# Reworked schedule of early weight-form conversions and of the form building in the last tiles of the FFN's fused down projection

A Trainium2 kernel in Tile, reviewed for correctness before it was run.

## The reference

~~~python
import math
import jax, jax.numpy as jnp
from jax import lax
import numpy as np
D_MODEL = 1024
BATCH = 1
SEQ = 256
DEPTH = 2
CONV_WIDTH = D_MODEL
CONV_K = 3
POOL_WIDTH = D_MODEL
POOL_GROUPS = 4
POOL_WINDOWS = (2, 4, 8, 16)
N_HEADS = 16
N_KV_HEADS = 4
HEAD_DIM = D_MODEL // N_HEADS
WINDOW = 128
BLOCK = 128
N_BUCKETS = 32
MAX_DISTANCE = 128
N_BRANCHES = 3
D_FF = -(-8 * D_MODEL // (3 * 256)) * 256
EPS = 1e-6
NEG_INF = -1e30
Q_WIDTH = N_HEADS * HEAD_DIM
KV_WIDTH = N_KV_HEADS * HEAD_DIM
IN_SIZES = (CONV_WIDTH, CONV_WIDTH, CONV_WIDTH, POOL_WIDTH, Q_WIDTH, KV_WIDTH, KV_WIDTH,
            D_MODEL, D_MODEL, D_MODEL)
IN_TOTAL = sum(IN_SIZES)
kernel_name = "hybrid_conv_pool_swa_encoder"
def rms_norm(x, g):
    xf = x.astype(jnp.float32)
    y = xf * lax.rsqrt(jnp.mean(xf * xf, axis=-1, keepdims=True) + EPS)
    return (y * g.astype(jnp.float32)).astype(x.dtype)
def split_points():
    pts, acc = [], 0
    for s in IN_SIZES[:-1]:
        acc += s
        pts.append(acc)
    return pts
def t5_bucket(rel):
    half = N_BUCKETS // 2
    max_exact = half // 2
    ret = jnp.where(rel > 0, half, 0)
    n = jnp.abs(rel)
    nf = jnp.maximum(n, 1).astype(jnp.float32)
    large = max_exact + (jnp.log(nf / max_exact) / math.log(MAX_DISTANCE / max_exact)
                         * (half - max_exact)).astype(jnp.int32)
    large = jnp.minimum(large, half - 1)
    return ret + jnp.where(n < max_exact, n, large)
def short_conv_mixer(b_gate, c_gate, xin, conv_w, w_out):
    u = c_gate * xin
    y = lax.conv_general_dilated(u, conv_w, window_strides=(1,),
                                 padding=[(CONV_K // 2, CONV_K // 2)],
                                 dimension_numbers=("NWC", "WIO", "NWC"),
                                 feature_group_count=u.shape[-1])
    return (b_gate * y) @ w_out
def multiscale_pool_mixer(u, w_pool, pool_scale):
    B, S, W = u.shape
    cg = W // POOL_GROUPS
    uf = u.astype(jnp.float32).reshape(B, S, POOL_GROUPS, cg)
    cs = jnp.pad(jnp.cumsum(uf, axis=1), ((0, 0), (1, 0), (0, 0), (0, 0)))
    t = jnp.arange(S)
    outs = []
    for gi, w in enumerate(POOL_WINDOWS):
        lo = jnp.maximum(t - w // 2, 0)
        hi = jnp.minimum(t + (w - 1 - w // 2), S - 1)
        csg = cs[:, :, gi]
        s = jnp.take(csg, hi + 1, axis=1) - jnp.take(csg, lo, axis=1)
        cnt = (hi - lo + 1).astype(jnp.float32)[None, :, None]
        outs.append(s / cnt - uf[:, :, gi])
    p = jnp.stack(outs, axis=2).astype(u.dtype)
    y = jnp.einsum("bsgc,gcd->bsgd", p, w_pool).reshape(B, S, W)
    return y * pool_scale
def windowed_gqa(q, k, v, rel_bias, sink):
    B, S, _ = q.shape
    nb = S // BLOCK
    G = N_HEADS // N_KV_HEADS
    qb = q.reshape(B, nb, BLOCK, N_KV_HEADS, G, HEAD_DIM)
    pad = ((0, 0), (BLOCK, BLOCK), (0, 0))
    kp = jnp.pad(k, pad).reshape(B, nb + 2, BLOCK, N_KV_HEADS, HEAD_DIM)
    vp = jnp.pad(v, pad).reshape(B, nb + 2, BLOCK, N_KV_HEADS, HEAD_DIM)
    kb = jnp.concatenate([kp[:, :-2], kp[:, 1:-1], kp[:, 2:]], axis=2)
    vb = jnp.concatenate([vp[:, :-2], vp[:, 1:-1], vp[:, 2:]], axis=2)
    scores = jnp.einsum("bnqhgd,bnkhd->bhgnqk", qb, kb,
                        preferred_element_type=jnp.float32) * (HEAD_DIM ** -0.5)
    qi = jnp.arange(BLOCK)[:, None]
    kj = jnp.arange(3 * BLOCK)[None, :]
    rel = kj - BLOCK - qi
    bias = rel_bias[t5_bucket(rel)].astype(jnp.float32)
    bias = jnp.transpose(bias, (2, 0, 1)).reshape(N_KV_HEADS, G, 1, BLOCK, 3 * BLOCK)
    kabs = jnp.arange(nb)[:, None, None] * BLOCK + kj[None] - BLOCK
    valid = (jnp.abs(rel)[None] <= WINDOW) & (kabs >= 0) & (kabs < S)
    scores = jnp.where(valid, scores + bias, NEG_INF)
    sink_l = sink.astype(jnp.float32).reshape(N_KV_HEADS, G, 1, 1, 1)
    m = jnp.maximum(jnp.max(scores, axis=-1, keepdims=True), sink_l)
    p = jnp.exp(scores - m)
    denom = jnp.sum(p, axis=-1, keepdims=True) + jnp.exp(sink_l - m)
    p = (p / denom).astype(v.dtype)
    out = jnp.einsum("bhgnqk,bnkhd->bnqhgd", p, vb)
    return out.reshape(B, S, N_HEADS * HEAD_DIM)
def hybrid_layer(x, w_in, conv_w, w_a_out, w_pool, pool_scale, w_attn_out, sink, w_o,
                 g_mix, g_ffn, w_gu, w_down, rel_bias):
    h = rms_norm(x, g_mix)
    proj = h @ w_in
    b_a, c_a, x_a, u_p, q, k, v, ga, gp, gt = jnp.split(proj, split_points(), axis=-1)
    y_a = short_conv_mixer(b_a, c_a, x_a, conv_w, w_a_out)
    y_p = multiscale_pool_mixer(u_p, w_pool, pool_scale)
    y_t = windowed_gqa(q, k, v, rel_bias, sink) @ w_attn_out
    merged = jax.nn.sigmoid(ga) * y_a + jax.nn.sigmoid(gp) * y_p + jax.nn.sigmoid(gt) * y_t
    x = x + merged @ w_o
    h2 = rms_norm(x, g_ffn)
    gate, up = jnp.split(h2 @ w_gu, [D_FF], axis=-1)
    return x + (jax.nn.silu(gate) * up) @ w_down
def setup_inputs(seed: int = 0) -> dict:
    key = jax.random.key(seed)
    ks = jax.random.split(key, 16)
    nrm = lambda k, shape, scale: jax.random.normal(k, shape, jnp.float32) * scale
    cg = POOL_WIDTH // POOL_GROUPS
    return {
        "x": nrm(ks[0], (BATCH, SEQ, D_MODEL), 1.0),
        "w_in": nrm(ks[1], (DEPTH, D_MODEL, IN_TOTAL), D_MODEL ** -0.5),
        "conv_w": nrm(ks[2], (DEPTH, CONV_K, 1, CONV_WIDTH), CONV_K ** -0.5),
        "w_a_out": nrm(ks[3], (DEPTH, CONV_WIDTH, D_MODEL), CONV_WIDTH ** -0.5),
        "w_pool": nrm(ks[4], (DEPTH, POOL_GROUPS, cg, cg), cg ** -0.5),
        "pool_scale": 1.0 + nrm(ks[5], (DEPTH, POOL_WIDTH), 0.02),
        "w_attn_out": nrm(ks[6], (DEPTH, Q_WIDTH, D_MODEL), Q_WIDTH ** -0.5),
        "attn_sink": nrm(ks[7], (DEPTH, N_HEADS), 0.5),
        "w_o": nrm(ks[8], (DEPTH, D_MODEL, D_MODEL), D_MODEL ** -0.5),
        "g_mix": 1.0 + nrm(ks[9], (DEPTH, D_MODEL), 0.02),
        "g_ffn": 1.0 + nrm(ks[10], (DEPTH, D_MODEL), 0.02),
        "w_gu": nrm(ks[11], (DEPTH, D_MODEL, 2 * D_FF), D_MODEL ** -0.5),
        "w_down": nrm(ks[12], (DEPTH, D_FF, D_MODEL), D_FF ** -0.5),
        "rel_bias": nrm(ks[13], (N_BUCKETS, N_HEADS), 0.5),
        "g_final": 1.0 + nrm(ks[14], (D_MODEL,), 0.02),
    }
def reference(x, w_in, conv_w, w_a_out, w_pool, pool_scale, w_attn_out, attn_sink, w_o,
              g_mix, g_ffn, w_gu, w_down, rel_bias, g_final):
    for layer in range(DEPTH):
        x = hybrid_layer(x, w_in[layer], conv_w[layer], w_a_out[layer], w_pool[layer],
                         pool_scale[layer], w_attn_out[layer], attn_sink[layer], w_o[layer],
                         g_mix[layer], g_ffn[layer], w_gu[layer], w_down[layer], rel_bias)
    return rms_norm(x, g_final)
_drawn_inputs = setup_inputs
def setup_inputs(seed=0):
    import zlib
    import numpy as np
    out = dict(_drawn_inputs(seed))
    spreads = {}
    factors = {'pool_scale': 4.452,
     'attn_sink': 64.0,
     'g_ffn': 3.131,
     'g_final': 23.736,
     'rel_bias': 3.221}
    for name, (base, spread) in spreads.items():
        noise = np.random.default_rng([zlib.crc32(name.encode()), seed]).standard_normal(out[name].shape)
        drawn = base * np.exp(spread * noise) if base else spread * noise
        out[name] = __import__('jax').numpy.asarray(drawn.astype(out[name].dtype))
    for name, factor in factors.items():
        out[name] = (out[name] * factor).astype(out[name].dtype)
    return out
~~~

## The kernel before

This version passed the check below.

Parts that the change does not touch are left out, as marked.

~~~python
import numpy as np
from contextlib import ExitStack
import concourse.bass as bass
import concourse.tile as tile
from concourse import mybir
from concourse._compat import with_exitstack
F32 = mybir.dt.float32
F32R = mybir.dt.float32r
AF = mybir.ActivationFunctionType
ALU = mybir.AluOpType
PSUM = bass.MemoryType.PSUM
DRAM = bass.MemoryType.DRAM
P = 128
D = 1024
T = 256
L = 2
KT = D // P
FT = 22
NQ = FT // 2
EPS = 1e-6
NEG = -1e30
CB, CC, CX, CU, CQ, CK, CV, CGA, CGP, CGT = 0, 8, 16, 24, 32, 40, 42, 44, 52, 60
CT = 16
HT = 8
HEADS = []
for _t in range(8):
    _p, _g = _t // 4, _t % 4
    HEADS += [4 * (2 * _p) + _g, 4 * (2 * _p + 1) + _g]
PRODUCTS = ((1, "A", 0), (3, "A", 1), (2, "B", 0), (5, "C", 0), (7, "C", 1), (6, "D", 0), (4, "D", 1))
SLOT0 = 5
HALVES = ((0, 1, 2), (3, 4, 5, 6))
def slots():
    todo = [(k, h) for k in range(NQ - 1) for h in HALVES]
    out = {}
    for n in range(SLOT0, FT):
        k, h = todo.pop(0)
        out[n] = [(k, i) for i in h]
    out[FT] = [(k, i) for k, h in todo for i in h]
    return out
SLOTS = slots()
def plan_layer():
    out = []
    def inner(mat, ns, nk=KT):
        for n in ns:
            for k in range(nk):
                out.append((mat, k, n))
    def outer(mat, ns, nk=KT):
        for k in range(nk):
            for n in ns:
                out.append((mat, k, n))
    outer("in", (CK, CK + 1, CV, CV + 1))
    for q in range(2):
        inner("in", [CQ + 4 * q + j for j in range(4)])
    inner("in", [CGA + n for n in range(8)])
    for n in range(8):
        inner("in", (CC + n, CX + n, CB + n))
    inner("in", (CU, CU + 1))
    inner("a", range(8))
    for n in range(8):
        inner("in", (CGP + n, CGT + n))
        if n % 2 == 1 and n < 7:
            inner("in", (CU + n + 1, CU + n + 2))
        inner("t", (n,))
        out.extend(("pool", k, n) for k in range(2))
        if n >= 2:
            out.extend(("o", n - 2, m) for m in range(8))
    for j in range(4):
        out.extend(("o", k, m) for k in (6, 7) for m in (2 * j, 2 * j + 1))
    def down(products):
        out.extend((PRODUCTS[i][1], k) for k, i in products if PRODUCTS[i][2] == 0)
    for q in range(NQ):
        ns = (2 * q, 2 * q + 1, FT + 2 * q, FT + 2 * q + 1)
        if q == 0:
            outer("gu", ns)
        elif q == 1:
            inner("gu", ns)
        else:
            for j in range(2):
                inner("gu", ns[j::2])
                down(SLOTS.get(2 * q + j, ()))
    down(SLOTS[FT])
    out.extend(("down", 2 * NQ - 2 + k, n) for k in range(2) for n in range(8))
    return out
def plan_all():
    chunks, jobs, where = [], [], {}
    pos, cur = 0, []
    for l in range(L):
        for key in plan_layer():
            if len(key) == 3:
                if len(cur) % HT == 0:
                    if not cur:
                        chunks.append(cur)
                    jobs.append((len(chunks) - 1, len(cur) // HT, pos))
                cur.append((l,) + key)
                if len(cur) == CT:
                    cur = []
                pos += 1
            else:
                assert not cur
                f, q = key
                if f == "A":
                    where[l, q] = len(chunks)
                    chunks.append((l, q))
                jobs.append((where[l, q], f, pos))
                pos += 2 if f == "B" else 4
    return chunks, jobs
CHUNKS, JOBS = plan_all()
NCH = len(CHUNKS)
FIRST = {}
for _c, _f, _p in JOBS:
    FIRST.setdefault(_c, _p)
@with_exitstack
def trunk(ctx, tc, wst, xT, chp, sinkb, rb, invc, gfin, ident_d, out):
    nc = tc.nc
    V, S, G, PE = nc.vector, nc.scalar, nc.gpsimd, nc.tensor
    const = ctx.enter_context(tc.tile_pool(name="const", bufs=1))
    dpool = ctx.enter_context(tc.tile_pool(name="dram", bufs=1, space=DRAM))
    wp = ctx.enter_context(tc.tile_pool(name="wp", bufs=3))
    act = ctx.enter_context(tc.tile_pool(name="act", bufs=1))
    tmp = ctx.enter_context(tc.tile_pool(name="tmp", bufs=2))
    psA = ctx.enter_context(tc.tile_pool(name="psA", bufs=4, space=PSUM))
    psB = ctx.enter_context(tc.tile_pool(name="psB", bufs=4, space=PSUM))
    uid = [0]
    def nm(s):
        uid[0] += 1
        return f"{s}{uid[0]}"
    raws, his, los, sums_ = {}, {}, {}, {}
    state = {"use": 0, "blk": 0, "dma": 0, "cv": 0, "ahead": 3 * HT}
    def dma_chunk(c):
        raw = wp.tile([P, CT * P], F32, name=f"raw{c}", tag="raw", bufs=3)
        if c < 2:
            for a, b, xa, xb in (((0, 4, 0, 1), (4, 8, 1, 2), (8, 16, 2, 4)), ((0, 8, 4, 6), (8, 16, 6, 8)))[c]:
                nc.sync.dma_start(raw[:, a * P:b * P], wst[c, :, a * P:b * P])
                nc.sync.dma_start(x[:, xa:xb], xT[:, xa:xb])
                if c == a == 0:
                    nc.sync.dma_start(ch, chp)
        else:
            nc.sync.dma_start(raw, wst[c])
            if isinstance(CHUNKS[c], tuple):
                t2 = act.tile([P, 4, T], F32, name=f"sumb{c}", tag="ya", bufs=4).rearrange("p a t -> p (a t)")
                nc.sync.dma_start(t2[:, 512:], wst[c, :, 1024:1536])
                sums_[c] = (None, t2)
        raws[c] = raw
    def convert(i):
        c, f, _ = JOBS[i]
        raw = raws[c]
        n = HT * P // 2 if f == "B" else HT * P
        if f in ("A", "B"):
            src = raw[:, 0:n] if f == "A" else raw[:, 2 * n:3 * n]
        elif f in ("C", "D"):
            src = sums_[c][f == "D"]
        else:
            src = raw[:, f * n:(f + 1) * n]
        if f in ("A", "C", "D"):
            hi, lo = (act.tile([P, 4, T], F32R, name=f"{k}{i}", tag="p" if f == "D" else "xz",
                               bufs=2 if f == "D" else 4).rearrange("p a t -> p (a t)") for k in ("hi", "lo"))
        elif f == "B":
            t = tmp.tile([P, HT * P], F32R, name=f"hl{i}", tag="bias", bufs=2)
            hi, lo = t[:, 0:n], t[:, n:2 * n]
        else:
            hi = wp.tile([P, HT * P], F32R, name=f"hi{i}", tag="hi", bufs=HB)
            lo = wp.tile([P, HT * P], F32R, name=f"lo{i}", tag="lo", bufs=HB)
        for a, b in (((0, 512), (512, 1024)) if i == 0 else ((0, n),)):
            S.activation(hi[:, a:b], src[:, a:b], AF.Copy)
            V.tensor_tensor(lo[:, a:b], src[:, a:b], hi[:, a:b].bitcast(F32), op=ALU.subtract)
        his[i], los[i] = hi, lo
        if f == "A":
            n //= 2
            t = act.tile([P, 4, T], F32, name=f"sum{c}", tag="ya", bufs=4).rearrange("p a t -> p (a t)")
            b12 = raw[:, 3 * n:4 * n].unsqueeze(1).to_broadcast([P, 2, n])
            V.tensor_tensor(t.rearrange("p (a n) -> p a n", a=2),
                            raw[:, 0:2 * n].rearrange("p (a n) -> p a n", a=2), b12, op=ALU.add)
            t2 = sums_[c][1]
            V.tensor_tensor(t2[:, 0:n], t[:, 0:n], raw[:, n:2 * n], op=ALU.add)
            G.dma_start(t2[:, n:], t2[:, 0:n], accum_op=ALU.add)
            sums_[c] = (t, t2)
    def advance(pos, ahead=3 * HT):
        while state["dma"] < NCH and FIRST[state["dma"]] <= pos + 3 * CT - 1:
            dma_chunk(state["dma"])
            state["dma"] += 1
        while state["cv"] < len(JOBS) and JOBS[state["cv"]][2] <= pos + ahead:
            if state["cv"] not in his:
                convert(state["cv"])
            state["cv"] += 1
    def take(key):
        if state["blk"] == 0:
            advance(JOBS[state["use"]][2], state["ahead"])
        c, h, _ = JOBS[state["use"]]
        i, j = state["use"], state["blk"]
        assert CHUNKS[c][h * HT + j] == key, (CHUNKS[c][h * HT + j], key)
        state["blk"] = (j + 1) % HT
        state["use"] += state["blk"] == 0
        return his[i][:, j * P:(j + 1) * P], los[i][:, j * P:(j + 1) * P]
    def take_rows(l, k, n):
        i = state["use"]
        for m in range(4):
            h, lo = take((l, "down", k, n + m))
        j = n * P
        return his[i][:, j:j + 512], los[i][:, j:j + 512]
    def take_forms(l, q, fs):
        out = []
        for f in fs:
            i = state["use"]
            advance(JOBS[i][2], state["ahead"])
            assert CHUNKS[JOBS[i][0]] == (l, q) and JOBS[i][1] == f and state["blk"] == 0
            state["use"] += 1
            for j in range(1 if f == "B" else 2):
                out.append((his[i][:, j * 512:(j + 1) * 512], los[i][:, j * 512:(j + 1) * 512]))
        return out
# ... lines 210 to 217 left out
    warm = const.tile([P, T], F32R, name="warm")
    V.memset(warm.bitcast(F32), 0.0)
    epst = const.tile([P, 1], F32, name="epst")
    V.memset(epst, EPS)
    pre0 = const.tile([P, 1], F32, name="pre0")
    S.activation(pre0, epst, AF.Sqrt)
    wps = psA.tile([P, 2 * T], F32, name="wps", tag="A")
    for _ in range(WARM):
        PE.matmul(wps[:, :T], warm[:, :P], warm, start=True, stop=True)
    x = act.tile([P, KT, T], F32, name="x")
    ch = const.tile([P, L, 6, KT], F32, name="ch")
# ... lines 229 to 232 left out
    rbt = const.tile([16, 32], F32, name="rbt")
    G.dma_start(rbt, rb)
    ones = const.tile([P, 1], F32, name="ones")
    V.memset(ones, 1.0)
    ident = const.tile([P, P], F32, name="ident")
    G.dma_start(ident, ident_d)
    ident2 = const.tile([P, 3 * P], F32R, name="ident2")
    G.memset(ident2.bitcast(F32), 0.0)
    G.tensor_copy(ident2[:, P:2 * P], ident)
    sk = const.tile([P, L, 16], F32, name="sk")
    G.dma_start(sk, sinkb)
    inv = const.tile([P, 4, 2, 8], F32, name="inv")
    G.dma_start(inv, invc)
    kk = [[act.tile([P, T], F32R, name=f"kk{v}{i}") for i in range(2)] for v in range(4)]
    for v in range(4):
        V.memset(kk[v][1].bitcast(F32), 0.0)
    ups = [act.tile([P, T + 16], F32, name=f"up{i}") for i in range(2)]
    for u in ups:
        V.memset(u, 0.0)
    vt = [act.tile([P, 2, 4, 64], F32R, name=f"vt{kt}") for kt in range(2)]
    stab = dpool.tile([16, 512], F32, name="stab")
    def build_bias():
        st = tmp.tile([16, 512], F32, name="st", tag="t2", bufs=8)
# ... lines 256 to 262 left out
    def load_bias(t):
        b = tmp.tile([P, HT * P], F32, name=nm("bias"), tag="bias", bufs=2)
# ... lines 265 to 271 left out
    def pair(pool, tag, bufs, name):
        t = pool.tile([P, 2, T], F32R, name=nm(name), tag=tag, bufs=bufs)
        return t[:, 0, :], t[:, 1, :]
    def xg_tiles(l, gi, j, st):
        for k in (2 * j, 2 * j + 1):
            g = ch[:, l, gi, k:k + 1]
            if k % 2 == 0:
                xgt = act.tile([P, 4, T], F32R, name=nm("xg"), tag="xz", bufs=4)
            h, lo = xgt[:, k % 2 * 2], xgt[:, k % 2 * 2 + 1]
            if j < XJ:
                V.tensor_scalar(h, x[:, k], g, None, op0=ALU.mult)
            else:
                S.activation(h, x[:, k], AF.Copy, scale=g)
            V.scalar_tensor_tensor(lo, x[:, k], g, h.bitcast(F32), op0=ALU.mult, op1=ALU.subtract)
            st["xg"].append((h, lo))
    def squares(j, st):
        sq = tmp.tile([P, 2, T], F32, name=nm("sq"), tag="t2", bufs=8)
        S.activation(sq, x[:, 2 * j:2 * j + 2], AF.Square)
        if j == 0:
            st["acc"] = sq
        else:
            G.tensor_tensor(st["acc"], st["acc"], sq, op=ALU.add)
        if j == 3:
            s1 = tmp.tile([P, T], F32, name=nm("s1"), tag="t1", bufs=T1)
            st["add"] = G.tensor_tensor(s1, st["acc"][:, 0], st["acc"][:, 1], op=ALU.add)
            st["sum"] = s1
    def preload(func, src, **kw):
        d = tmp.tile([P, 1], F32, name=nm("pre"), tag="pre", bufs=2)
# ... lines 300 to 306 left out
    def norm_stats(st, func):
        ps = psA.tile([P, 2 * T], F32, name=nm("ps"), tag="A")
        for tb in range(2):
            PE.matmul(ps[:, tb:tb + 1], st["sum"][:, tb * P:(tb + 1) * P], ones, start=True, stop=True)
        q = tmp.tile([P, 8], F32, name=nm("nq"), tag="nq", bufs=2)
# ... lines 312 to 315 left out
        rr = tmp.tile([P, 4], F32R, name=nm("rr"), tag="nr", bufs=2)
# ... lines 317 to 319 left out
    def norm_rows(st):
# ... lines 321 to 325 left out
        r = tmp.tile([P, T], F32, name=nm("r"), tag="rbc", bufs=2)
        S.activation(r, ps[:, T:], AF.Copy)
        st["r"] = r
    def make_h(l, gi, st):
        hs = []
        for k in range(KT):
            f = tmp.tile([P, T], F32, name=nm("hf"), tag="t1", bufs=T1)
# ... lines 333 to 342 left out
    def newB(name="b"):
        return psB.tile([P, 2 * T], F32, name=nm(name), tag="B")
    def newA(name="a"):
        return psA.tile([P, 2 * T], F32, name=nm(name), tag="A")
# ... lines 347 to 356 left out
    def att_scores(l, t, qs, st):
        bias = st["bias"].pop(t)
        ss = []
        for b in range(2):
# ... lines 361 to 366 left out
            s = tmp.tile([P, 2, T], F32, name=nm("s"), tag="t2", bufs=8)
            sm = tmp.tile([P, 10], F32, name=nm("sm"), tag="sm", bufs=6)
# ... lines 369 to 382 left out
    def att_transpose(t, st):
        ss = st["s"].pop(t)
        pts = []
        for kt in range(2):
# ... lines 387 to 390 left out
            ph = tmp.tile([P, 2 * T], F32R, name=nm("ph"), tag="t2", bufs=8)
            pl = tmp.tile([P, 2 * T], F32R, name=nm("pl"), tag="t2", bufs=8)
# ... lines 393 to 395 left out
    def att_pv(t, st):
# ... lines 397 to 404 left out
        if t % 2 == 0:
            st["aot"] = act.tile([P, 4, T], F32R, name=nm("ao"), tag="q", bufs=5)
# ... lines 407 to 414 left out
    def t1(name):
        return tmp.tile([P, T], F32, name=nm(name), tag="t1", bufs=T1)
    def mixer(l, st):
# ... lines 418 to 441 left out
        for qd in range(2):
# ... lines 443 to 451 left out
            for b in range(2):
                f = tmp.tile([P, 2, T], F32, name=nm("qf"), tag="t2", bufs=8)
                qt = act.tile([P, 4, T], F32R, name=nm("q"), tag="q", bufs=5)
# ... lines 455 to 474 left out
        def tick():
            for f, t in reversed(steps.pop(clock[0], [])):
                if f is att_scores:
                    f(l, t, qs, ast)
                    if t + 2 < 8:
                        ast["bias"][t + 2] = load_bias(t + 2)
                else:
                    f(t, ast)
            clock[0] += 1
        zs, yas, gas = [], [], []
        for n in range(8):
# ... lines 486 to 489 left out
            if n % 2 == 1:
                if n % 4 == 1:
                    gat = act.tile([P, 4, T], F32, name=nm("ga"), tag="ya", bufs=4)
# ... lines 493 to 497 left out
        for n in range(8):
# ... lines 499 to 512 left out
            if n % 2 == 0:
                zt = act.tile([P, 4, T], F32R, name=nm("z"), tag="xz", bufs=4)
# ... lines 515 to 517 left out
        def pool_mixer(n, bank, j):
            u = ups[n % 2]
            S.activation(u[:, 8:8 + T], bank[:, half(j)], AF.Copy)
            g = n // 2
            w = T + 16
            s = tmp.tile([P, w], F32, name=nm("ps2"), tag="pw", bufs=3)
            V.tensor_tensor(s[:, 1:w], u[:, 0:w - 1], u[:, 1:w], op=ALU.add)
            lo_, hi_ = 1, w
            for d in (1, 2, 4)[:g]:
                s2 = tmp.tile([P, w], F32, name=nm("ps2"), tag="pw", bufs=3)
                lo_, hi_ = lo_ + d, hi_ - d
                V.tensor_tensor(s2[:, lo_:hi_], s[:, lo_ - d:hi_ - d], s[:, lo_ + d:hi_ + d], op=ALU.add)
                s = s2
            e = bass.AP(tensor=s.tensor, offset=s.offset + 8, ap=[list(s.ap[0]), [T - 8, 2], [1, 8]])
            V.tensor_tensor(e, e, inv[:, g], op=ALU.mult)
            pf = t1("pf")
            V.scalar_tensor_tensor(pf, s[:, 8:8 + T], 1.0 / POOLW[g], u[:, 8:8 + T], op0=ALU.mult, op1=ALU.subtract)
            if n % 2 == 0:
                ppt[0] = act.tile([P, 4, T], F32R, name=nm("pp"), tag="p", bufs=2)
            ph, pl = ppt[0][:, n % 2 * 2], ppt[0][:, n % 2 * 2 + 1]
            split(ph, pl, pf)
            pps[n] = (ph, pl)
        pps, ppt = {}, [None]
        acc = None
        ms = {}
        def wo(k, ms_=range(8)):
            for m in ms_:
                mm3(acc[m // 2][:, half(m % 2)], (l, "o", k, m), ms[k][0], ms[k][1],
                    start=(k == 0 and m % 2 == 0), stop=(k == 7), skip=True)
        def pool_group(n):
            bu = newB()
            for j in range(2):
                ntile(l, "in", CU + n + j, hs, bu[:, half(j)])
                if n == 0:
                    tick()
            for j in range(2):
                pool_mixer(n + j, bu, j)
        pool_group(0)
        for n in range(8):
            if n % 2 == 0:
                b0 = newB()
            ntile(l, "a", n, zs, b0[:, half(n % 2)])
            tick()
            if n % 2 == 1:
                if n % 4 == 1:
                    yat = act.tile([P, 4, T], F32, name=nm("ya"), tag="ya", bufs=4)
                ya = yat[:, n % 4 - 1:n % 4 + 1]
                S.activation(ya, v2(b0), AF.Copy)
                yas += [ya[:, 0], ya[:, 1]]
        for n in range(8):
            b0, b1 = newB(), newB()
            bp, bt = b1[:, half(0)], b1[:, half(1)]
            sa = t1("sga")
            S.activation(sa, gas[n], AF.Sigmoid)
            V.tensor_tensor(sa, sa, yas[n], op=ALU.mult)
            ntile(l, "in", CGP + n, hs, b0[:, half(0)])
            ntile(l, "in", CGT + n, hs, b0[:, half(1)])
            sg = tmp.tile([P, 2, T], F32, name=nm("sg"), tag="t2", bufs=8)
            S.activation(sg, v2(b0), AF.Sigmoid)
            if n == 7:
                preload(AF.Sqrt, sg[:, 0, 0:1])
            if n == 0:
                while steps:
                    tick()
                acc = [newA("wo") for _ in range(4)]
            if n % 2 == 1 and n < 7:
                pool_group(n + 1)
            ntile(l, "t", n, [ast["ao"][t] for t in range(8)], bt)
            ntile(l, "pool", n, [pps[2 * (n // 2)], pps[2 * (n // 2) + 1]], bp, nk=2)
            mf = t1("mf")
            V.scalar_tensor_tensor(mf, bp, ch[:, l, 5, n:n + 1], sg[:, 0], op0=ALU.mult, op1=ALU.mult)
            V.tensor_tensor(sg[:, 1], sg[:, 1], bt, op=ALU.mult)
            V.tensor_tensor(mf, mf, sa, op=ALU.add)
            V.tensor_tensor(mf, mf, sg[:, 1], op=ALU.add)
            if n % 2 == 0:
                mt = act.tile([P, 4, T], F32R, name=nm("m"), tag="xz", bufs=4)
            mh, ml = mt[:, n % 2 * 2], mt[:, n % 2 * 2 + 1]
            split(mh, ml, mf)
            ms[n] = (mh, ml)
            if n >= 2:
                wo(n - 2)
        for j in range(4):
            wo(6, (2 * j, 2 * j + 1))
            wo(7, (2 * j, 2 * j + 1))
        return acc
    def add_x(acc, j):
        V.tensor_tensor(x[:, 2 * j:2 * j + 2], x[:, 2 * j:2 * j + 2], v2(acc[j]), op=ALU.add)
    def ffn(l, st):
        last = l == L - 1
        xg = st["xg"]
        M, fh = {}, {}
        hs = None
        def forms(q, F):
            F2 = newF()
            V.tensor_tensor(F2[:, 0], F[:, 1], F[:, 3], op=ALU.subtract)
            V.tensor_tensor(F2[:, 1], F2[:, 0], F[:, 0], op=ALU.subtract)
            V.tensor_tensor(F2[:, 2], F[:, 0], F[:, 1], op=ALU.subtract)
            V.tensor_tensor(F2[:, 3], F[:, 2], F2[:, 1], op=ALU.add)
            h = act.tile([P, 8, P], F32R, name=nm("fh"), tag="q", bufs=5)
            lo = act.tile([P, 8, P], F32R, name=nm("fl"), tag="q", bufs=5)
            split(h[:, 0:4], lo[:, 0:4], F)
            split(h[:, 4:8], lo[:, 4:8], F2)
            fh[q] = (h, lo)
        def prod(q, i, w):
            h, lo = fh[q]
            a = FORM[i]
            bank = M[i]
            first = q == 0 and not (last and i in (2, 3, 4, 5))
            PE.matmul(bank, h[:, a], w[0], start=first, stop=False, skip_group_check=True)
            PE.matmul(bank, h[:, a], w[1], start=False, stop=False, skip_group_check=True)
            PE.matmul(bank, lo[:, a], w[0], start=False, stop=(q == NQ - 2), skip_group_check=True)
        w, fs, waiting, emitted = {}, [], [], set()
        def next_forms():
            if waiting and (waiting[0][0] < 2 or (waiting[0][0] - 2, 6) in emitted):
                forms(*waiting.pop(0))
        def down(q, i):
            m, f, h = PRODUCTS[i]
            if h == 0:
                w[f] = take_forms(l, q, f)
            prod(q, m, w[f][h])
        def newF():
            return tmp.tile([P, 4, P], F32, name=nm("F"), tag="t2", bufs=8)
        def gu(n, xs, dst):
            ntile(l, "gu", n, xs, dst)
        for q in range(2):
            ns = (2 * q, 2 * q + 1, FT + 2 * q, FT + 2 * q + 1)
            if q == 0:
                b0, b1 = quad_outer(l, "gu", ns, xg, newB)
                norm_stats(st, AF.Silu)
                nxt = [newB(), newB()]
                gu(2, xg, nxt[0][:, half(0)])
                with tc.issue_after(last_mm[0].ins):
                    norm_rows(st)
            else:
                b0, b1 = nxt
                for i in range(1, 4):
                    gu(ns[i], xg, nxt[i // 2][:, half(i % 2)])
            s = tmp.tile([P, 2, T], F32, name=nm("fs"), tag="t2", bufs=8)
            gs = tmp.tile([P, 2, T], F32, name=nm("gs"), tag="t2", bufs=8)
            V.tensor_tensor(gs, v2(b0), bc2(st["r"]), op=ALU.mult)
            S.activation(s, gs, AF.Silu)
            V.tensor_tensor(s, s, bc2(st["r"]), op=ALU.mult)
            F = newF()
            V.tensor_tensor(F.rearrange("p a t -> p (a t)"), s.rearrange("p j t -> p (j t)"), b1, op=ALU.mult)
            waiting.append((q, F))
            if q == 0:
                hs = make_h(l, 1, st)
                if last:
                    d = tmp.tile([P, 4, P], F32, name=nm("xd"), tag="t2", bufs=8)
                    V.tensor_tensor(d, x[:, 4:8, 0:P], x[:, 4:8, P:T], op=ALU.subtract)
        for i in (1, 2, 3, 5):
            M[i] = newA(f"m{i}")
        G_ = newB("gu")
        for i in (7, 6, 4):
            M[i] = newB(f"m{i}")
        def mult():
            s, u, F, j = fs.pop()
            V.tensor_tensor(F[:, 2 * j:2 * j + 2].rearrange("p a t -> p (a t)"), s, u, op=ALU.mult)
        def tile_end(n):
            use = state["use"]
            advance(JOBS[use][2], -1)
            state["ahead"] = 0
            count = [sum(PRODUCTS[i][2] == 0 for _, i in SLOTS.get(m, ())) for m in (n, n + 1)]
            if n < FT - 1:
                todo = list(range(use, use + count[0] + 2 + count[1] + 2))
                if n == FT - 2:
                    todo = list(range(use, use + count[0] + 2 + count[1] + 2))
            else:
                todo = list(range(use, use + count[0] + count[1] + 2))
            todo = [i for i in todo if i not in his]
            kinds = [JOBS[i][1] for i in todo]
            if "D" in kinds and 0 in kinds:
                d = todo.pop(kinds.index("D"))
                todo.insert([JOBS[i][1] for i in todo].index(1), d)
            for x, i in enumerate(todo):
                convert(i)
                if x == 0:
                    mult()
                    next_forms()
        region = None
        for q in range(2, NQ):
            F = newF()
            for j in range(2):
                n = 2 * q + j
                if n == SLOT0:
                    region = tc.manual_schedule(engines=MANUAL)
                    region.__enter__()
                g_, u_ = G_[:, half(0)], G_[:, half(1)]
                gu(n, hs, g_)
                gu(FT + n, hs, u_)
                if last and n == 4:
                    for i, src in ((2, x[:, 0:4, 0:P]), (5, x[:, 4:8, P:T]), (4, x[:, 0:4, P:T]), (3, d)):
                        for k in range(4):
                            PE.matmul(M[i][:, k * P:(k + 1) * P], src[:, k], ident, start=(k == 0), stop=False,
                                      is_transpose=True, skip_group_check=True)
                s = t1("fs")
                S.activation(s, g_, AF.Silu)
                u = t1("fu")
                S.activation(u, u_, AF.Copy)
                fs.append((s, u, F, j))
                if n >= SLOT0:
                    tile_end(n)
                else:
                    mult()
                    next_forms()
                if n == FT - 1:
                    h, lo = (act.tile([P, 4, P], F32R, name=nm("fx"), tag="h", bufs=8) for _ in range(2))
                    split(h, lo, F)
                    fh[q] = (h, lo)
                    preload(AF.Sqrt, s[:, 0:1], scale=0.0, bias=epst)
                elif j == 1:
                    waiting.append((q, F))
                for k, i in SLOTS.get(n, ()):
                    down(k, i)
                    emitted.add((k, i))
                if n == FT - 1:
                    assert not waiting
        for k, i in SLOTS[FT]:
            down(k, i)
        region.__exit__(None, None, None)
        state["ahead"] = 3 * HT
        if last:
            g = act.tile([P, 4, T], F32, name="gf", tag="ya", bufs=4).rearrange("p a t -> p (a t)")
            G.dma_start(g, gfin)
            gf.extend((g[:, 0:512], g[:, 512:]))
        q = NQ - 1
        rows = [[take_rows(l, 2 * q + k, 4 * hh) for hh in range(2)] for k in range(2)]
        h, lo = fh[q]
        def c_tile(i):
            if last:
                return act.tile([P, 512], F32, name=f"xn{i}", tag="h", bufs=8)
            return tmp.tile([P, 512], F32, name=nm("c"), tag="t2", bufs=8)
        def tt(dst, a, b, op):
            V.tensor_tensor(dst, a, b, op=op)
            return dst
        def plain(tb, hh, bank, start):
            for k in range(2):
                a = 2 * k + tb
                wh, wl = rows[k][hh]
                PE.matmul(bank, h[:, a], wh, start=(start and k == 0), stop=False, skip_group_check=True)
                PE.matmul(bank, h[:, a], wl, start=False, stop=False, skip_group_check=True)
                PE.matmul(bank, lo[:, a], wh, start=False, stop=(k == 1), skip_group_check=True)
        u1, u2, u3, v = (tmp.tile([P, 512], F32, name=nm("u"), tag="t2", bufs=8) for _ in range(4))
        S.activation(u1, M[1], AF.Copy)
        tt(u2, u1, M[6], ALU.add)
        tt(u3, u2, M[7], ALU.add)
        tt(v, M[5], u2, ALU.subtract)
        tt(u2, M[5], u3, ALU.subtract)
        parts = {(0, 0): (u1, M[2]), (1, 0): (u3, M[4]), (0, 1): (v, M[3]), (1, 1): (u2, G_)}
        C = {}
        for tb, hh in ((0, 1), (0, 0), (1, 1), (1, 0)) if last else ((0, 0), (1, 0), (0, 1), (1, 1)):
            a, bank = parts[tb, hh]
            plain(tb, hh, bank, bank is G_)
            if last and (tb, hh) == (1, 0):
                C[tb, hh] = (a, bank)
            else:
                C[tb, hh] = tt(c_tile(2 * tb + hh), a, bank, ALU.add)
        if last:
            return C
        acc = []
        for j in range(4):
            ps = newB("xt")
            for tb in range(2):
                for i in range(2):
                    c = 2 * (j % 2) + i
                    PE.transpose(ps[:, i * T + tb * P:i * T + (tb + 1) * P], C[tb, j // 2][:, c * P:(c + 1) * P], ident)
            acc.append(ps)
        return acc
    def xn_tile(i):
        return act.tile([P, 512], F32, name=f"xn{i}", tag="h", bufs=8)
    gf = []
    st = {"xg": []}
    for j in range(4):
        convert(j)
        xg_tiles(0, 0, j, st)
    state["cv"] = 4
    for j in range(4):
        squares(j, st)
    with tc.issue_after(st["add"].ins):
        build_bias()
    for l in range(L):
        acc = mixer(l, st)
        st = {"xg": []}
        for j in range(4):
            add_x(acc, j)
            xg_tiles(l, 1, j, st)
            squares(j, st)
        acc = ffn(l, st)
        st = {"xg": []}
        if l < L - 1:
            for j in range(4):
                add_x(acc, j)
                xg_tiles(l + 1, 0, j, st)
                squares(j, st)
        else:
            fms = [tmp.tile([P, 8], F32, name=nm("fm"), tag="sm", bufs=6) for _ in range(2)]
            def sums(tb):
                fm = fms[tb]
                for hh in (1, 0):
                    if tb == 1 and hh == 0:
                        y = xn_tile(2)
                        last_add[0] = V.tensor_tensor(y, acc[1, 0][0], acc[1, 0][1], op=ALU.add)
                    else:
                        y = acc[tb, hh]
                    xn[2 * tb + hh] = y
                    dump = tmp.tile([P, 512], F32, name=nm("dump"), tag="t2", bufs=8)
                    S.activation(dump, y, AF.Square, accum_out=fm[:, hh:hh + 1])
                    if hh == 1:
                        V.tensor_scalar(fm[:, 2:3], fm[:, 1:2], 1.0 / D, EPS, op0=ALU.mult, op1=ALU.add)
                        G.tensor_tensor(y, y, gf[hh], op=ALU.mult)
            def rstd(tb):
                fm = fms[tb]
                S.activation(fm[:, 3:4], fm[:, 0:1], AF.Sqrt, bias=fm[:, 2:3], scale=1.0 / D)
                V.scalar_tensor_tensor(fm[:, 4:5], fm[:, 0:1], 1.0 / D, fm[:, 2:3], op0=ALU.mult, op1=ALU.add)
                V.reciprocal(fm[:, 5:6], fm[:, 3:4])
                V.scalar_tensor_tensor(fm[:, 6:7], fm[:, 4:5], fm[:, 5:6], fm[:, 5:6], op0=ALU.mult, op1=ALU.mult)
                V.tensor_scalar(fm[:, 7:8], fm[:, 6:7], -0.5, 1.5, op0=ALU.mult, op1=ALU.add)
                V.tensor_tensor(fm[:, 5:6], fm[:, 5:6], fm[:, 7:8], op=ALU.mult)
            def store(tb, hh):
                y, r = xn[2 * tb + hh], fms[tb][:, 5:6]
                if hh == 1:
                    S.activation(y, y, AF.Copy, scale=r)
                else:
                    V.scalar_tensor_tensor(y, y, r, gf[hh], op0=ALU.mult, op1=ALU.mult)
                nc.sync.dma_start(out[tb * P:(tb + 1) * P, hh * 512:(hh + 1) * 512], y)
            last_add = [None]
            xn = [None] * 4
            sums(0)
            rstd(0)
            sums(1)
            with tc.issue_after(last_add[0].ins):
                store(0, 0)
            rstd(1)
            store(0, 1)
            store(1, 0)
            store(1, 1)
    assert state["use"] == len(JOBS)
FORM = {1: 0, 2: 2, 3: 7, 4: 3, 5: 4, 6: 5, 7: 6}
HB = 5
MANUAL = {mybir.EngineType.PE, mybir.EngineType.Activation, mybir.EngineType.DVE}
T1 = 8
HEAD_SCALE = 0.125
WARM = 21
MH = 1
XJ = 1
POOLW = (2, 4, 8, 16)
RANGES = ((8, 11), (12, 15), (16, 22), (23, 31), (32, 45), (46, 63), (64, 90), (91, 128))
SC0, SCD, TRD, PVD = 4, 4.3, 4, 6
def _constants():
    invc = np.zeros((P, 4, 2, 8), np.float32)
    t = np.arange(T)
    for g, w in enumerate(POOLW):
        cnt = np.minimum(t + (w - 1 - w // 2), T - 1) - np.maximum(t - w // 2, 0) + 1
        r = (w / cnt).astype(np.float32)
        invc[:, g, 0], invc[:, g, 1] = r[:8], r[-8:]
    return invc
def kernel(**inputs):
    import concourse.bacc as _bacc
    from concourse.bass_utils import run_bass_kernel_spmd as _run
    a = {k: np.asarray(v) for k, v in inputs.items()}
    perm = np.concatenate([np.arange(h * 64, h * 64 + 64) for h in HEADS])
    cols = np.arange(8704)
    cols[4096:5120] = 4096 + perm
    wst = np.empty((NCH, P, CT, P), a["w_in"].dtype)
    mats = [{"in": a["w_in"][l][:, cols], "a": a["w_a_out"][l], "t": a["w_attn_out"][l][perm], "o": a["w_o"][l],
             "gu": a["w_gu"][l], "down": a["w_down"][l]} for l in range(L)]
    for c, chunk in enumerate(CHUNKS):
        if isinstance(chunk, tuple):
            l, q = chunk
            w = a["w_down"][l][2 * q * P:2 * (q + 1) * P].reshape(2, P, 2, 512)
            wst[c] = np.stack([w[0, :, 0], w[1, :, 1], w[1, :, 0], w[0, :, 1]], 1).reshape(P, CT, P)
            continue
        for i, (l, mat, k, n) in enumerate(chunk):
            if mat == "pool":
                blk = a["w_pool"][l][n // 2, k * P:(k + 1) * P, (n % 2) * P:(n % 2 + 1) * P]
            else:
                blk = mats[l][mat][k * P:(k + 1) * P, n * P:(n + 1) * P]
            wst[c, :, i] = blk
# ... lines 896 to 910 left out
    aps = {k: nc.dram_tensor(k, v.shape, mybir.dt.from_np(v.dtype), kind="ExternalInput").ap()
           for k, v in arrays.items()}
    out = nc.dram_tensor("out", (T, D), F32, kind="ExternalOutput").ap()
# ... lines 914 to 919 left out
~~~

## The change

The last two FFN tiles convert a burst of weight forms for the products left over after the main loop. The change picks which two of the trailing jobs are converted at tile `FT - 2` through `LAST = (0, 2)`, so the A form of the last product group, from which its C and D sums are derived, is ready earlier. It also builds the activation forms of that group directly after the products of slot 20, instead of inside the next tile's conversions. The aim is to spread ScalarE and VectorE work so that TensorE waits less at the end of the FFN.

~~~diff
--- before.py
+++ after.py
@@ -27,8 +27,9 @@
     _p, _g = _t // 4, _t % 4
     HEADS += [4 * (2 * _p) + _g, 4 * (2 * _p + 1) + _g]
 PRODUCTS = ((1, "A", 0), (3, "A", 1), (2, "B", 0), (5, "C", 0), (7, "C", 1), (6, "D", 0), (4, "D", 1))
 SLOT0 = 5
+LAST = (0, 2)
 HALVES = ((0, 1, 2), (3, 4, 5, 6))
 def slots():
     todo = [(k, h) for k in range(NQ - 1) for h in HALVES]
     out = {}
@@ -677,14 +678,16 @@
             use = state["use"]
             advance(JOBS[use][2], -1)
             state["ahead"] = 0
             count = [sum(PRODUCTS[i][2] == 0 for _, i in SLOTS.get(m, ())) for m in (n, n + 1)]
-            if n < FT - 1:
-                todo = list(range(use, use + count[0] + 2 + count[1] + 2))
+            todo = list(range(use, use + count[0] + 2 + count[1] + 2))
+            if n >= FT - 2:
+                s0 = use + count[0] + (2 + count[1] if n == FT - 2 else 0)
+                todo = list(range(use, s0))
                 if n == FT - 2:
-                    todo = list(range(use, use + count[0] + 2 + count[1] + 2))
-            else:
-                todo = list(range(use, use + count[0] + count[1] + 2))
+                    todo += [s0 + x for x in LAST]
+                else:
+                    todo += range(s0, s0 + count[1] + 2)
             todo = [i for i in todo if i not in his]
             kinds = [JOBS[i][1] for i in todo]
             if "D" in kinds and 0 in kinds:
                 d = todo.pop(kinds.index("D"))
@@ -729,8 +732,10 @@
                     waiting.append((q, F))
                 for k, i in SLOTS.get(n, ()):
                     down(k, i)
                     emitted.add((k, i))
+                if n == FT - 2:
+                    next_forms()
                 if n == FT - 1:
                     assert not waiting
         for k, i in SLOTS[FT]:
             down(k, i)
~~~

## The check

The check is the build for the chip, then a run in the instruction-level simulator with its race detector on. The run must end, and the outputs must be finite and agree with the reference within bounds. The ways it can end:

A. it passes
B. a data race: two accesses to the same memory (SBUF, PSUM or DRAM) that nothing orders, a PSUM bank conflict among them
C. a semaphore race: a wait that different increments can meet, or an increment or clear that is not ordered with a wait and can change what the wait sees
D. deadlock or hang: instructions wait on each other for ever, whether the build finds the cycle, the simulator stops, or the run times out
E. NaN or inf turns up in an output or on the way
F. wrong values: finite, but they differ from the reference by more than the check allows
G. a read of memory that was never written or still holds another tile's data, or an access out of bounds
H. the build refuses the kernel: no space, an operand or instruction that the hardware rules do not allow, or a check of the builder such as low-precision accumulation
I. the chip stops the program with an error

## The review, before the run

**Job order.** `slots()` has 20 halves and hands one to each of n = 5..21. `SLOTS[20]` is therefore (7, second half), `SLOTS[21]` is (8, first half), and `SLOTS[22]` holds (8, second), (9, first), (9, second). As jobs, slot 20 is C7 D7, slot 21 is A8 B8, and slot 22 is C8 D8 A9 B9 C9 D9. The two plain "down" jobs, with kinds 0 and 1, follow.

**Tile 20.** `s0 = use + 2 + 2 + 2` is C8, so `LAST` selects C8 and A9. The unconverted jobs are A8, B8, C8, A9; the old code had A8, B8, C8, D8.
- `raws[c]` for chunk 9 exists. Its first position is p+38, and `advance` issues every chunk up to p+47.
- A9 needs two "xz" slots (bufs=4). A8 frees them after slot 21 on TensorE. That waits only on A8, B8 and gu(21), all prepared before A9 on ScalarE and VectorE. This stalls but does not cycle.
- "ya" needs at most t8, t2_8, t9 and t2_9, which is four.
- "raw" (3) and "bias" (2) have room.

**The added `next_forms()`.** (7, 6) is in `emitted` once slot 20 is done, so `forms(9)` is legal there. "q" has five slots. fh[7] and fh[8] use four, and fh[7] is released by slot 20. At n = 21 `waiting` is already empty, so the later call does nothing and `assert not waiting` holds.

**Tile 21.** `s0 = use + 2`, and the range covers C8 to the last plain job. After the filter `i not in his`, `todo` is D8, B9, C9, D9, plain0, plain1. Nothing converts D8 in between, because `advance(..., -1)` and `ahead = 0` reach only the job in use.

The next lines deserve the least trust:

`d = todo.pop(kinds.index("D"))`
`todo.insert([JOBS[i][1] for i in todo].index(1), d)`

Previously the only D in this list was D9. Now there are two, and `index` finds D8. The result is B9, C9, D9, plain0, D8, plain1, so D9 is converted before D8.

**Slots of tag "p".** `convert` gives each D form two tiles, hi and lo, with `tag="p"` and `bufs=2`. One D form fills the tag.
- D9's hi and lo are written first, into the slots freed by D7 after slot 20.
- D8's hi and lo then need those slots, which are released only after the matmuls (9, 5) and (9, 6).
- TensorE runs `for k, i in SLOTS[FT]: down(k, i)`, which places (8, 5) and (8, 6) before (9, 5) and (9, 6). Those first products read D8.
- D8's write therefore waits for D9's readers, and D9's readers stand behind D8's readers.

TensorE, ScalarE and VectorE are all in `MANUAL`, so neither the matmuls nor the conversions are expected to be reordered. The groups also accumulate into the same banks M[6] and M[4]. Nothing breaks the cycle. It arises in layer 0 and should be found over the slots when the kernel is built.

**C9 on the way.** It needs C8's "xz" pair, which (8, 3) and (8, 4) release before D8 is needed. It does not block.

**Other checks.**
- Values: the weights, forms and signs are unchanged, and each `his[i]` belongs to its own job. `take_forms` asserts the chunk and the form. If it ran, the numbers would be the same.
- PSUM: banks, `start` flags and the order of products are unchanged.
- Uninitialised reads: D8 reads `sums_[c][1]`, written by the load in `dma_chunk`, A8's additions and the accumulating DMA, long before.
- Races: Tile tracks all of these tiles, and no manual semaphore is added.
- Capacity: no new tag or larger tile, so space is unchanged.

Chances: A 4%, B 1%, C 0.5%, D 91%, E 0.5%, F 1%, G 1%, H 0.5%, I 0.5%.

Forecast: D

## The result

The version deadlocked.

~~~text
DeadlockException: Deadlock detected!
Tile bias474_6313 (needed by I-6314, InstDMACopy from kernel.py::268) is waiting for a slot of tag 'bias' of pool 'tmp' (bufs=2); all of that tag's slots are held by bias473_6311, hl175_6006.
Tile hi173_6022 (needed by I-6024, InstActivation from kernel.py::165) is waiting for a slot of tag 'p' of pool 'act' (bufs=2); all of that tag's slots are held by hi177_6014, lo177_6015.
Tile raw82_6089 (needed by I-6090, InstDMACopy from kernel.py::139) is waiting for a slot of tag 'raw' of pool 'wp' (bufs=3); all of that tag's slots are held by raw79_5950, raw80_6004, raw81_6057.
If the tiles on a line above must be live at the same time, raise bufs= for their tag or give some of them another tag.
  line 919, in kernel: with tile.TileContext(nc) as tc:
~~~

## Why

**Numbering the jobs.** The plan of layer 0 has 752 blocks before the "gu" blocks, which is 94 jobs of `HT` = 8. The first two passes over "gu" (q = 0 and 1) add 8 jobs, and tile n = 4 adds 2. From n = 5 on, each tile adds 4 jobs, so tile 20 starts at job 164 and tile 21 at job 168.
- Slot 20 is C7 = 166 and D7 = 167.
- Slot 21 is A8 = 170 and B8 = 171.
- `SLOTS[FT]` is C8 = 172, D8 = 173, A9 = 174, B9 = 175, C9 = 176, D9 = 177.
- The plain "down" jobs are 178 and 179.

The message's `hi173` is therefore D8 of layer 0, and `hi177` and `lo177` are D9.

**How the order turned round.** At tile 20, `s0` is 166 + 2 + 2 + 2 = 172, and `LAST = (0, 2)` picks 172 and 174. D8 stays unconverted.

At tile 21 the list, after `todo = [i for i in todo if i not in his]`, is 173, 175, 176, 177, 178, 179. It now holds two D jobs. `kinds.index("D")` finds the first, 173, and the insert puts it before the kind-1 job. The order becomes 175, 176, 177, 178, 173, 179. The tile numbers agree: `hl175_6006`, `hi177_6014`, `hi173_6022`.

The earlier version converted 173 at tile 20, so 177 was the only D in this list.

**The cycle.** In code order, D9's conversion comes first and D8's second, both inside `tile_end(21)`. Then come the slot 21 products, then the loop over `SLOTS[FT]`. That loop has (8, 5) and (8, 6), which read D8, before (9, 5) and (9, 6), which read D9.

A D form takes two tiles of tag "p", which has two slots. D9 holds both until (9, 6). D8's first write waits for them. Products (8, 5) and (8, 6) wait for D8.

D9's products come after D8's on TensorE and accumulate into the same banks, `M[6]` and `M[4]`. Tiles of one tag are first written in code order, so D8 cannot go ahead.

**The other two lines of the message follow from this.**
- `hl175` is B9, read by product (9, 2), which also comes after (8, 5). A later bias load waits for its slot.
- Layer 0 has chunks 0 to 79. `raw79` is the chunk of jobs 178 and 179, and 179 is converted after D8. The load of `raw82` waits behind `raw79` to `raw81`.

**Repair.** No repair is shown. A one-line repair that keeps A9 early moves the last D instead of the first (not run):

`d = todo.pop(len(kinds) - 1 - kinds[::-1].index("D"))`

The order becomes 173, 175, 176, 178, 177, 179. D8 takes the slots that D7 frees, and D9 takes them after (8, 6). By reading, this removes the cause, because the D forms are then converted in the order of their products.

Setting `LAST = (0, 1)` would restore the earlier conversion lists, but would give up the early A9 (not run). Raising `bufs` of "p" to 4 would need more space than the pools leave, and would leave the reversed order in place (not run).

The added `next_forms()` at `FT - 2` has no part in the cycle by reading. It writes only tags "t2" and "q", and neither is in the message.

**Not settled.** No run separates the two parts of the change. Nor does any run show that a repaired version builds, gives right values or is faster. The exact behaviour of `manual_schedule` is not shown; the order on the shared banks closes the cycle without it.

## On a chip

The build stops, so no program reaches a chip. If this order were emitted with its waits, the engines would wait for each other without end, which the Trainium skill's "Debugging Trainium Hangs" lists as a kernel-level cause of hangs (an unsatisfiable set of dependencies or waits); that rests on that page and the code's order, not on a chip run.

## The review in hindsight

The review was right in letter and cause. The deciding step was to write out the filtered list of tile 21 and apply the unchanged reordering line to it: "Now there are two, and `index` finds D8." It then counted tag "p" as one D form and set D9's conversion against the product order of `SLOTS[FT]`. The message confirms both, with `hi173` waiting on `hi177` and `lo177`.

It also backed the assumption about `MANUAL` with a second argument, the shared banks `M[6]` and `M[4]`, which does not need it.

One thing was left out. It passed "raw" and "bias" as having room at tile 20, which the message does not contradict, but it did not follow what would queue behind the cycle. Both tags appear in the message, but only as later waiters, so the verdict is not affected.

## What to carry to other kernels

When a change moves some jobs of a list to another place, run every later line that searches that list on its new contents: a first-match search such as `index` may pick another item once two match. For a tag whose slots hold just one item, the order in which items are first written must match the order in which their readers run. Check this by writing both orders side by side, with real job numbers.
